# A change to a kernel

A Trainium2 kernel in raw Bass. Each change is traced through the code before it is run; then its result is given, and at the end why.

## The inputs

From the reference program:

~~~python
D_MODEL = 1024
BATCH = 1
SEQ = 1024
DEPTH = 1
CHUNK = 64
D_MLSTM = D_MODEL // 2
D_POOL = D_MODEL - D_MLSTM
N_HEADS = 4
HEAD_DIM = D_MLSTM // N_HEADS
CONV_WIDTH = 4
POOL_WINDOWS = (2, 4, 8, 16)
N_POOL_GROUPS = len(POOL_WINDOWS)
POOL_GROUP_DIM = D_POOL // N_POOL_GROUPS
N_EXPERT_GROUPS = 4
EXPERTS_PER_GROUP = 8
N_EXPERTS = N_EXPERT_GROUPS * EXPERTS_PER_GROUP
TOP_K = 2
D_EXPERT = D_MODEL // 2
MOE_BLOCK = 128
EPS = 1e-6
COL_U = 0
COL_V = COL_U + D_MLSTM
COL_O = COL_V + D_MLSTM
COL_I = COL_O + D_MLSTM
COL_F = COL_I + N_HEADS
COL_P = COL_F + N_HEADS
IN_COLS = COL_P + D_POOL
N_MIXERS = 3
N_HEADS_2 = 16
HEAD_DIM_2 = D_MODEL // N_HEADS_2
Q_BLOCK = 128
SG_CHUNK = 128
SG_WIDTH = D_MODEL
SG_GROUPS = 8
SG_GROUP_DIM = SG_WIDTH // SG_GROUPS
CONV_WIDTH_2 = 31
D_FF = 4 * D_MODEL
N_A = (DEPTH + 2) // N_MIXERS
N_B = (DEPTH + 1) // N_MIXERS
N_C = DEPTH // N_MIXERS
_drawn_inputs = setup_inputs
def setup_inputs(seed=0):
    out = dict(first_inputs(seed))
    for name, value in second_inputs(seed + 1).items():
        if name != "x":
            out[name + "_2"] = value
    return out
def setup_inputs(seed=0):
    import zlib
    import numpy as np
    out = dict(_drawn_inputs(seed))
    spreads = {}
    factors = {'b_igate': 200.0,
     'mlstm_norm_g': 3.845,
     'b_pool': 3.77,
     'b_router_group': 4.393,
     'b_router_expert': 4.141,
     'final_g': 2.733,
     'norm_mix_2': 7.982,
     'fox_q_norm_2': 8.0,
     'fox_k_norm_2': 8.0,
     'norm_mlp_2': 8.0}
    for name, (base, spread) in spreads.items():
        noise = np.random.default_rng([zlib.crc32(name.encode()), seed]).standard_normal(out[name].shape)
        drawn = base * np.exp(spread * noise) if base else spread * noise
        out[name] = jnp.asarray(drawn.astype(out[name].dtype))
    for name, factor in factors.items():
        out[name] = (out[name] * factor).astype(out[name].dtype)
    return out
~~~

## The kernel

This version passes the check below. Parts that the changes do not touch are left out, as marked.

~~~python
from contextlib import ExitStack
import concourse.bass as bass
from concourse import mybir
F32 = mybir.dt.float32
F32R = mybir.dt.float32r
I32 = mybir.dt.int32
U32 = mybir.dt.uint32
BF16 = mybir.dt.bfloat16
ALU = mybir.AluOpType
ACT = mybir.ActivationFunctionType
X = mybir.AxisListType.X
P = 128
S = 1024
D = 1024
TT = S // P
KT = D // P
# ... lines 17 to 24 left out
NE = 32
EG = 4
EPG = NE // EG
NG = EG + NE
# ... lines 29 to 31 left out
MAXB = S * 2 // P + NE
HF = 16
DH = 64
PAIRS = HF // 2
FF = 4096
FB = FF // HALF
def build(nc, a, out):
    top = ExitStack()
    with top:
        def sbuf(ctx, name, shape, dt=F32):
            return ctx.enter_context(nc.sbuf_tensor(name, shape, dt))
# ... lines 43 to 52 left out
        psum = top.enter_context(nc.psum_tensor("psum", [P, 8, HALF], F32))
        bank = [psum[:, i, :] for i in range(8)]
# ... lines 55 to 79 left out
def mixer(nc, a, sbuf, sem, psum, bank, ident, ones, mhalf, mods, x1_dram, normed_dram, moe_dram, rows_dram, chosen):
# ... lines 81 to 85 left out
    with ExitStack() as ctx:
# ... lines 87 to 113 left out
        wr = sbuf(ctx, "w_router", [P, KT, NG])
        br = sbuf(ctx, "b_router", [1, NG])
# ... lines 116 to 138 left out
        s_ma, s_ms, s_me, s_mw = [sem("m_" + n) for n in ("acc", "sums", "row", "stored")]
        s_x = [sem(f"y_x{n}") for n in range(4)]
        s_sq, s_e, s_rs, s_sc, s_h, s_tr, s_hh, s_hl = [sem("y_" + n) for n in
            ("square", "eps", "rstd", "scaled", "h", "turned", "h_high", "h_low")]
# ... lines 143 to 148 left out
        r_z, r_abs, r_ln, r_ch, r_exp, r_st, r_tr, r_pk = [sem("g_" + n) for n in
            ("mask", "abs", "log", "chain", "exp", "stored", "turned", "columns")]
# ... lines 151 to 172 left out
        d_x, d_x1, d_xn = [[sem(f"d_{n}{u}") for u in range(2)] for n in ("x", "x1", "normed")]
# ... lines 174 to 177 left out
        c_den, c_rc, c_sq, c_se, c_rs, c_cf, c_hn, c_h, c_t1, c_y, c_bp = [sem("r_" + n) for n in
            ("den", "recip", "square", "eps", "rstd", "factor", "hn", "turned", "gated", "y", "skip")]
        n_x1, n_sq, n_e, n_rs, n_sc, n_xn, n_tr, n_ht, n_lg, n_lc, n_gain, n_ch = [sem("norm_" + n) for n in
            ("x1", "square", "eps", "rstd", "scaled", "normed", "turned", "hT", "logits", "copied", "gain", "choice")]
        tiles = ([("u", m, m * P) for m in range(HM)] + [("g", 0, 3 * DM)] + [("o", m, 2 * DM + m * P) for m in range(HM)] +
                 [("p", m, 3 * DM + 2 * HM + m * P) for m in range(HM)] + [("v", m, DM + m * P) for m in range(HM)])
        NT = len(tiles)
        first = {kind: [t[0] for t in tiles].index(kind) for kind in "ugpvo"}
        groups = [(0, 0), (1, 0), (0, 1), (1, 1)] + [(n, hf) for n in range(2, NT) for hf in range(2)]
# ... lines 187 to 189 left out
        quota = [8, 4, 4, 4, 4] + [7] * (NT - 5)
        until = [min(NP, sum(quota[:n + 1])) for n in range(NT)]
        summed_in = [max(2, next(n for n in range(NT) if until[n] >= KT * (b + 1)) + 1) for b in range(len(later))]
# ... lines 193 to 202 left out
        with nc.Block() as block:
            @block.sync
            def _(sp):
# ... lines 206 to 223 left out
                def piece(j):
                    b, k = divmod(j, KT)
# ... lines 226 to 260 left out
                for n in range(NT):
                    if n + 2 < NT:
                        weights(n + 2)
                    if n == 0:
# ... lines 265 to 270 left out
                        sp.dma_start(wr[:, :, EG:NG], a["w_router_expert"][0].rearrange("(p k) n -> p k n", k=KT)).then_inc(d_router, 16)
                        sp.dma_start(br[:, 0:EG], a["b_router_group"]).then_inc(d_router, 16)
                        sp.dma_start(br[:, EG:NG], a["b_router_expert"]).then_inc(d_router, 16)
# ... lines 274 to 293 left out
                sp.wait_ge(s_lo, NT - 1)
# ... lines 295 to 301 left out
                sp.wait_ge(s_lo, NT)
# ... lines 303 to 329 left out
            def _(pool):
# ... lines 331 to 342 left out
                for t in range(TT):
# ... lines 344 to 346 left out
                    pool.tensor_tensor(stat[:, t, 1:2], stat[:, t, 0:1], mhalf[:], ALU.pow).then_inc(s_rs, 1)
# ... lines 348 to 405 left out
                pool.wait_ge(ev, 2 * NT)
                for i in range(TT + 2):
# ... lines 408 to 410 left out
                    if n >= 0:
# ... lines 412 to 414 left out
                        pool.tensor_tensor(stat[:, n, 1:2], stat[:, n, 0:1], mhalf[:], ALU.pow).then_inc(n_rs, 1)
                    if i < TT:
# ... lines 417 to 423 left out
                        pool.tensor_tensor(cst[:, 4, :], cst[:, 3, :], mhalf[:].to_broadcast([P, HM]), ALU.pow).then_inc(c_rs, 1)
# ... lines 425 to 429 left out
            def _(act):
# ... lines 431 to 436 left out
                def square(t):
                    act.wait_ge(s_x[t % 4], 16 * (t // 4 + 1))
                    if t >= 1:
                        act.wait_ge(s_sq, t)
                    act.activation(sq[:], xr[:, t % 4, :], ACT.Square, accum_out=stat[:, t, 0:1]).then_inc(s_sq, 1)
# ... lines 442 to 451 left out
                def evac(n, hf):
# ... lines 453 to 463 left out
                    elif kind == "p":
                        ins = act.activation(pp[:, m, at], src, ACT.Copy)
                    elif kind == "o":
# ... lines 467 to 485 left out
                for t in range(4):
                    square(t)
# ... lines 488 to 491 left out
                for t in range(TT):
                    h_high(t)
                    if t + 4 < TT:
                        square(t + 4)
# ... lines 496 to 503 left out
                for n in range(2, NT):
# ... lines 505 to 507 left out
                    if n >= NT - 2:
                        for hf in range(2):
                            pool_out(2 * (n - NT + 2), hf)
                    evac(n, 0)
                    if n >= NT - 2:
                        for hf in range(2):
                            pool_out(2 * (n - NT + 2) + 1, hf)
                    evac(n, 1)
                    if n + 2 < NT:
# ... lines 517 to 551 left out
                act.wait_ge(mm, 2 * NT)
# ... lines 553 to 613 left out
            def _(dve):
# ... lines 615 to 624 left out
                def piece(j):
                    b, k = divmod(j, KT)
# ... lines 627 to 709 left out
                for n in range(NT):
# ... lines 711 to 718 left out
                    if n + 2 < NT:
# ... lines 720 to 753 left out
                dve.wait_ge(mm, 2 * NT)
                out_low(0)
                for i in range(TT + 3):
# ... lines 757 to 802 left out
                    if 0 <= lg < TT:
                        dve.wait_ge(n_lg, lg + 1)
                        dve.tensor_copy(gl8[:, lg, 0:EG], bank[7][:, 0:EG]).then_inc(n_lc, 1)
                        dve.tensor_copy(lg_row[:], bank[7][:, EG:NG]).then_inc(n_lc, 1)
# ... lines 807 to 851 left out
            def _(pe):
# ... lines 853 to 909 left out
                for n in range(2, NT):
                    pe.wait_ge(s_lo, n + 1)
                    for hf in range(2):
                        pe.wait_ge(ev, place[n - 2, hf])
                        product(n, hf)
                        if n >= NT - 3 and 0 <= 2 * (n - NT + 3) + hf - 1 < HM:
                            pool_product(2 * (n - NT + 3) + hf - 1)
# ... lines 917 to 947 left out
                def out_product(ks, mark):
                    for k in ks:
# ... lines 950 to 953 left out
                    if mark is not None:
# ... lines 955 to 959 left out
                pe.wait_ge(ev, 2 * NT)
                pe.wait_ge(s_sl, HM)
                for i in range(TT + 3):
# ... lines 963 to 989 left out
                    if 0 <= lg < TT:
# ... lines 991 to 993 left out
                        for k in range(KT):
                            pe.matmul(bank[7][:, 0:NG], hTt[:, k, :], wr[:, k, :], start=(k == 0), stop=False)
                        pe.matmul(bank[7][:, 0:NG], ones[0:1, :], br[:], start=False, stop=True).then_inc(n_lg, 1)
# ... lines 997 to 1036 left out
def moe(nc, a, sbuf, sem, psum, bank, ident, ones, mhalf, mods, x1_dram, normed_dram, moe_dram, x2_out, chosen):
    gl8, gm8, em8, oh, mem, io = chosen
    with ExitStack() as ctx:
# ... lines 1040 to 1042 left out
        slots = sbuf(ctx, "slots", [P, MAXB + 1], I32)
# ... lines 1044 to 1054 left out
        with ExitStack() as c2:
# ... lines 1056 to 1102 left out
            t_c, t_cm, t_rk, t_ch, t_bt, t_be, t_np, t_row, t_oh, t_sl, t_st, t_go, t_ex, t_x1, t_tob = [sem("t_" + n) for n in
                ("consts", "before_mask", "ranks", "chain", "experts_turned", "block_experts", "pairs", "rows", "onehots", "slots", "slots_ready", "gate_in", "exps", "residual", "block_tokens")]
# ... lines 1105 to 1133 left out
            with nc.Block() as block:
# ... lines 1135 to 1170 left out
                def _(pool):
# ... lines 1172 to 1182 left out
                    pool.memset(slots[:, MAXB:MAXB + 1], 0).then_inc(t_c, 1)
# ... lines 1184 to 1186 left out
                    for m in range(3):
# ... lines 1188 to 1190 left out
                        pool.tensor_copy(idx[:, m % 2:m % 2 + 1], slots[:, m:m + 1]).then_inc(s_ix, 1)
# ... lines 1192 to 1194 left out
                    def gather(n, u, left):
                        if left >= 2:
                            v = 1 - u
                            pool.wait_ge(s_tr, n + 2)
                            pool.tensor_copy(idx[:, v:v + 1], slots[:, bass.ds(n + 3, 1)]).then_inc(s_ix, 1)
# ... lines 1200 to 1207 left out
                def _(pe):
# ... lines 1209 to 1213 left out
                    def project(b, s, par):
                        w = (wh[:, par].rearrange("p (k n) -> p k n", k=KT), wl[:, par].rearrange("p (k n) -> p k n", k=KT))
                        for k in range(KT):
                            if k % 4 == 0:
                                pe.wait_ge(s_wl, s * 2 + (k // 4 + 1))
                            ins = split_mm(pe, b, (hTh[:, k, :], hTl[:, k, :]), (w[0][:, k, :], w[1][:, k, :]), k == 0, k == KT - 1)
                            if k % 4 == 3:
                                ins.then_inc(s_us, 1)
# ... lines 1222 to 1247 left out
                    project(bank[2], 0, 0)
                    project(bank[3], 1, 1)
# ... lines 1250 to 1254 left out
                    def products(n, u, left):
                        if left >= 1:
                            pe.wait_ge(s_hl, n + 2)
                            pe.wait_ge(s_gg, n + 1)
                            project(bank[2], gate_at(n + 1), u)
                            project(bank[3], up_at(n + 1), 1 - u)
# ... lines 1261 to 1323 left out
                def _(dve):
# ... lines 1325 to 1372 left out
                    dve.tensor_copy(slots[:, 0:MAXB], bank[3][:, 0:MAXB]).then_inc(t_sl, 1)
# ... lines 1374 to 1399 left out
        with ExitStack() as c2:
# ... lines 1401 to 1407 left out
            s_fg, s_a, s_b, s_m, s_y, s_sq, s_e, s_rs, s_o = [sem("e_" + n) for n in ("gain", "first", "second", "gated", "residual", "square", "eps", "rstd", "out")]
            s_g = [[sem(f"e_gather{k}{u}") for u in range(4)] for k in range(2)]
            s_st = [sem("e_store0"), sem("e_store1")]
            with nc.Block() as block:
                @block.sync
                def _(sp):
                    sp.dma_start(fg[:], a["final_g"].rearrange("(o n) -> o n", o=1).to_broadcast([P, D])).then_inc(s_fg, 16)
                    sp.dma_start(grow[:], mods[GATE_F:GATE_F + 1, :].to_broadcast([P, D])).then_inc(s_fg, 16)
                    for t in range(TT):
                        sp.wait_ge(s_o, t + 1)
# ... lines 1418 to 1421 left out
                def _(pool):
                    def root(t):
                        pool.wait_ge(s_sq, t + 1)
                        pool.tensor_scalar(stat[:, t, 0:1], stat[:, t, 0:1], 1.0 / D, EPS, ALU.mult, ALU.add).then_inc(s_e, 1)
                        pool.wait_ge(s_e, t + 1)
                        pool.tensor_tensor(stat[:, t, 1:2], stat[:, t, 0:1], mhalf[:], ALU.pow).then_inc(s_rs, 1)
                    for t in range(TT):
# ... lines 1429 to 1434 left out
                        if t >= 3:
                            root(t - 3)
                    for t in range(TT - 3, TT):
                        root(t)
                @block.scalar
                def _(act):
                    def square(t):
                        act.wait_ge(s_y, t + 1)
                        if t >= 1:
                            act.wait_ge(s_sq, t)
                        act.activation(sq[:], x1[:, t, :], ACT.Square, accum_out=stat[:, t, 0:1]).then_inc(s_sq, 1)
                    for t in range(TT):
# ... lines 1447 to 1450 left out
                        if t >= 1:
                            square(t - 1)
                    square(TT - 1)
                @block.vector
                def _(dve):
                    def close(t):
# ... lines 1457 to 1459 left out
                        dve.scalar_tensor_tensor(xo[:, t % 2, :], x1[:, t, :], stat[:, t, 1:2], fg[:], ALU.mult, ALU.mult).then_inc(s_o, 1)
# ... lines 1461 to 1479 left out
def norm_turn(nc, ctx, tag, sbuf, sem, psum, ident, mhalf, gain_row, mods, scale_at, shift_at, hTh, hTl, src, src_dram, ahead=None):
# ... lines 1481 to 1487 left out
    s_sq, s_e, s_rs, s_sc, s_xn, s_tr, s_hi, s_lo, s_rows, s_gain = [sem(tag + "_" + n) for n in
        ("square", "eps", "rstd", "scaled", "normed", "turned", "high", "low", "mod_rows", "gain")]
# ... lines 1490 to 1492 left out
    with nc.Block() as block:
        @block.sync
        def _(sp):
# ... lines 1496 to 1500 left out
            if src_dram is not None:
# ... lines 1502 to 1507 left out
        def _(act):
# ... lines 1509 to 1511 left out
            for t in range(TT):
                if src_dram is not None:
# ... lines 1514 to 1522 left out
        def _(pool):
            for t in range(TT):
# ... lines 1525 to 1527 left out
                pool.tensor_tensor(stat[:, t, 1:2], stat[:, t, 0:1], mhalf[:], ALU.pow).then_inc(s_rs, 1)
        @block.vector
        def _(dve):
            def normed(t):
                dve.wait_ge(s_rs, t + 1)
                if t >= 2:
                    dve.wait_ge(s_tr, t - 1)
                dve.scalar_tensor_tensor(xn[:, t % 2, :], src[:, t % ring, :], stat[:, t, 1:2], gain[:], ALU.mult, ALU.mult).then_inc(s_sc, 1)
                dve.wait_ge(s_sc, t + 1)
                dve.tensor_tensor(xn[:, t % 2, :], xn[:, t % 2, :], shift[:], ALU.add).then_inc(s_xn, 1)
# ... lines 1538 to 1543 left out
            normed(0)
            for t in range(TT):
                if t + 1 < TT:
                    normed(t + 1)
# ... lines 1548 to 1557 left out
def attention(nc, a, sbuf, sem, psum, bank, ident, ones, mhalf, mods, x2_dram, f_dram, o_dram):
    w_pk = a["fox_w_in_2"][0].rearrange("(p k) n -> p k n", k=KT)
    with ExitStack() as outer:
# ... lines 1561 to 1613 left out
        with ExitStack() as c2:
            W3 = 3 * P
            QUADS = TT // 2
            NG = PAIRS * 2 * QUADS
            NT = PAIRS * TT
            NB = NT // 2
# ... lines 1620 to 1639 left out
            mone = sbuf(c2, "minus_one", [P, 1])
            mn = sbuf(c2, "row_min", [P, 4])
            rs = sbuf(c2, "row_sum", [P, 4])
            rows = (slice(0, DH), slice(DH, P))
            s_gain, s_gn, s_c = sem("a_gain"), sem("a_gain_scaled"), sem("a_consts")
            s_w, s_wh, s_wl = sem("a_w_loaded"), sem("a_w_high"), sem("a_w_low")
            s_pj, s_raw, s_vh, s_vl = sem("a_projected"), sem("a_qk_rows"), sem("a_v_high"), sem("a_v_low")
            s_sq, s_ss, s_e, s_rq, s_qn = sem("a_square"), sem("a_sums"), sem("a_eps"), sem("a_rstd"), sem("a_qk_normed")
            s_lg, s_add, s_ex, s_rc, s_p = sem("a_logits"), sem("a_forgotten"), sem("a_exp"), sem("a_recip"), sem("a_probs")
# ... lines 1649 to 1662 stand in the diff
            def probs(n, u):
                g = n % QUADS
                buf = po_ if g % 2 else pe_
# ... lines 1666 to 1673 stand in the diff
                    def weights(m):
                        i, c = divmod(m, 2)
                        if m >= 1:
                            sp.wait_ge(s_wl, m)
                        for g in range(3):
                            sp.dma_start(w[:, :, g * P:(g + 1) * P], w_pk[:, 4 * c:4 * c + 4, g * D + i * P:g * D + (i + 1) * P]).then_inc(s_w, 16)
# ... lines 1680 to 1692 left out
                    for i in range(PAIRS):
                        if i + 1 < PAIRS:
                            forget(i + 1, 0)
                            forget(i + 1, 1)
                        for m in (2 * i + 5, 2 * i + 6):
                            if m < 2 * PAIRS:
                                weights(m)
                        sp.wait_ge(s_o, 8 * i + 8)
                        sp.dma_start(o_dram[i * P:(i + 1) * P, :], o[:]).then_inc(s_st, 16)
                    sp.wait_ge(s_st, 16 * PAIRS)
                @block.gpsimd
                def _(pool):
                    pool.memset(cf[:], 0.0).then_inc(s_c, 1)
                    pool.memset(mone[:], -1.0).then_inc(s_c, 1)
                    pool.memset(kl[:].bitcast(F32), 0.0).then_inc(s_c, 1)
                    pool.tensor_copy(idb[:], ident[:]).then_inc(s_c, 1)
                    pool.wait_ge(s_c, 4)
                    pool.affine_select(out=cf[:], in_=cf[:], compare_op=ALU.is_ge, fill=-NEG, base=0,
                                       pattern=[[-1, P]], channel_multiplier=1).then_inc(s_c, 1)
# ... lines 1712 to 1739 stand in the diff
                        for k in ks:
                            if k == 0 and q >= 1:
                                pe.wait_ge(s_raw, q)
                                pe.wait_ge(s_vl, q)
                            if k % 4 == 0:
                                pe.wait_ge(s_wl, 2 * i + k // 4 + 1)
                            ins = split_mm(pe, bank[4][:, 0:W3], (hTh[:, k, at], hTl[:, k, at]), (wh[:, k, :], wl[:, k, :]), k == 0, k == KT - 1)
                            if k % 4 == 3:
                                ins.then_inc(s_pj, 1)
                    def logits(n, u):
                        if not 0 <= n < NG:
                            return
                        i, h, g = where(n)
                        t, j = 2 * g + u, 2 * n + u
                        b = 2 * (j % 2)
                        if u == 0:
                            pe.wait_ge(s_hi, z_batch[4 * i + g] + 1)
                            pe.wait_ge(s_lo, z_batch[4 * i + g] + 1)
                        if j >= 2:
                            pe.wait_ge(s_add, j - 1)
                        width = (t + 1) * P
                        at = slice(t * P, width)
                        for c in range(0, width, HALF):
                            m = min(HALF, width - c)
                            pe.matmul(bank[b + c // HALF][:, 0:m], qs[:, i % 2, h, at], kh[:, i % 2, h, c:c + m], start=True, stop=False)
# ... lines 1765 to 1770 stand in the diff
                            pe.wait_ge(s_hi, z - 1)
                            pe.wait_ge(s_lo, z - 1)
                        if b == 0:
                            pe.wait_ge(s_p, 2 * n + 2)
                        for s in (2 * b, 2 * b + 1):
                            for u in range(2):
                                if s > 2 * g + u:
                                    continue
                                at = (s % 2) * 2 * P + (u * P if s <= 2 * g else 0)
# ... lines 1780 to 1790 stand in the diff
                            if s <= 2 * g:
                                out_, at = bank[7][:, half:half + 2 * P], slice((s % 2) * 2 * P, (s % 2 + 1) * 2 * P)
                            else:
                                out_, at = bank[7][:, half + P:half + 2 * P], slice(2 * P, 3 * P)
                            pe.matmul(out_, v, pTh[:, y % 2, at], start=s == 0, stop=False)
# ... lines 1796 to 1801 stand in the diff
                            pe.wait_ge(s_lo, z - 1)
                        pe.wait_ge(s_qn, m + 1)
                        for x in range(2):
# ... lines 1805 to 1830 stand in the diff
                        i, c = divmod(m, 2)
                        act.wait_ge(s_w, 48 * (m + 1))
# ... lines 1833 to 1844 stand in the diff
                        if y >= 2:
# ... lines 1846 to 1859 stand in the diff
                            act.wait_ge(s_t, z_batch[q // 2 - 2] + 1)
                        act.activation(qk[:, q % 4, :], bank[4][:, 0:2 * P], ACT.Copy).then_inc(s_raw, 1)
# ... lines 1862 to 1872 stand in the diff
                        src = bank[5 + z % 2]
                        act.wait_ge(s_t, z + 1)
                        for h in range(2):
                            act.activation(qs[rows[h], i % 2, h, at], src[rows[h], 0:2 * P], ACT.Copy, scale=gq[rows[h], 2:3])
                            act.activation(kh[rows[h], i % 2, h, at], src[rows[h], 2 * P:HALF], ACT.Copy, scale=gq[rows[h], 1:2])
                            ins = act.activation(kh[rows[1 - h], i % 2, h, at], src[rows[h], 2 * P:HALF], ACT.Copy, scale=gq[rows[h], 1:2])
                        ins.then_inc(s_hi, 1)
# ... lines 1880 to 1916 stand in the diff
                            dve.wait_ge(s_f[h], 16 * (i + 1))
                        if n >= 2 and u == 0:
                            dve.wait_ge(s_t, z_block[n - 2, (n - 2) % QUADS] + 1)
                        dve.wait_ge(s_lg, j + 1)
                        b = 2 * (j % 2)
# ... lines 1922 to 1953 stand in the diff
                        src = bank[5 + z % 2]
                        dve.wait_ge(s_hi, z + 1)
                        for h in range(2):
                            dve.scalar_tensor_tensor(qs[rows[1 - h], i % 2, h, at], src[rows[h], 0:2 * P], gq[rows[h], 2:3],
                                                     qs[rows[h], i % 2, h, at].bitcast(F32), ALU.mult, ALU.subtract)
                            ins = dve.scalar_tensor_tensor(kl[rows[h], i % 2, h, at], src[rows[h], 2 * P:HALF], gq[rows[h], 1:2],
                                                           kh[rows[h], i % 2, h, at].bitcast(F32), ALU.mult, ALU.subtract)
                        ins.then_inc(s_lo, 1)
                    dve.wait_ge(s_gain, 64)
                    dve.tensor_scalar(gq[:, 2:3], gq[:, 0:1], -DH ** -0.5, None, ALU.mult).then_inc(s_gn, 1)
# ... lines 1964 to 1994 stand in the diff
        hi = {m: sbuf(c2, "fox_out_" + m + "_high", [P, KT, S], F32R) for m in ("o", "w")}
        lo = {m: sbuf(c2, "fox_out_" + m + "_low", [P, KT, S], F32R) for m in ("o", "w")}
        mix = sbuf(c2, "fox_mix", [P, 2, HALF])
        grow = sbuf(c2, "fox_gate_row", [P, D])
        src = {"o": o_dram.rearrange("(k p) n -> p k n", p=P), "w": a["fox_w_out_2"][0].rearrange("(k p) n -> p k n", p=P)}
        s_ld = {m: [sem("p_load_" + m + "0"), sem("p_load_" + m + "1")] for m in ld}
        s_x, s_hi, s_lo, s_m, s_g, s_r = [sem("p_" + n) for n in ("x2", "high", "low", "mm", "gated", "residual")]
        with nc.Block() as block:
# ... lines 2003 to 2018 left out
            def _(pe):
                def product(j, b, k):
                    t, hf = divmod(j, 2)
# ... lines 2022 to 2035 left out
            def _(dve):
# ... lines 2037 to 2041 left out
                for j in range(2 * TT):
                    t, hf = divmod(j, 2)
# ... lines 2044 to 2050 left out
def mlp(nc, a, sbuf, sem, psum, bank, ident, ones, mhalf, mods, x3, hTh, hTl, out):
    W = 2 * P
    NB = FF // W
    NO = 2 * TT
    with ExitStack() as c2:
# ... lines 2056 to 2077 left out
        s_h, s_rl, s_sq, s_gh, s_gl, s_o, s_r = [sem("h_" + n) for n in ("hidden", "relu", "squared", "g_high", "g_low", "out", "residual")]
        groups = [(0, 0), (1, 0), (0, 1), (1, 1)]
        def over_blocks(eng, body):
            with eng.Fori(0, NB // 2 - 1) as i:
                for u in range(2):
                    body(i * 2 + u, u, False)
            for u in range(2):
                body(NB - 2 + u, u, u == 1)
        with nc.Block() as block:
            @block.sync
            def _(sp):
# ... lines 2089 to 2098 left out
                for t in range(TT):
                    sp.wait_ge(s_r, (NB - 1) * NO + 2 * t + 2 + 4)
# ... lines 2101 to 2103 left out
            def _(pe):
                pe.sem_inc(s_h, 1)
                pe.sem_inc(s_o, 1)
                def products(n, u, last):
# ... lines 2108 to 2116 left out
                    for j in range(NO):
                        t, hf = divmod(j, 2)
# ... lines 2119 to 2126 left out
                        ins.then_inc(s_o, 1)
                over_blocks(pe, products)
            @block.scalar
            def _(act):
# ... lines 2131 to 2134 left out
                def step(n, u, last):
                    act.wait_ge(s_w2s, n + 1)
                    act.wait_ge(s_o, n * NO + 1)
# ... lines 2138 to 2152 left out
            def _(dve):
# ... lines 2154 to 2161 left out
                def step(n, u, last):
# ... lines 2163 to 2176 left out
                    for j in range(NO):
                        t, hf = divmod(j, 2)
# ... lines 2179 to 2181 left out
                        dve.wait_ge(s_o, n * NO + j + 2)
# ... lines 2183 to 2201 left out
~~~

## The check

Each version is built for the chip and then run in the instruction-level simulator with its race detector on. The run must end, and the outputs must be finite and agree with the reference within bounds. A version can fail by a data race, a semaphore race, a deadlock, NaN or inf, wrong values, a read of memory that it has not written, or a refusal by the build. The simulator fills memory that was never written with NaN and refuses most reads of bytes that still belong to an earlier tile. The race detector takes semaphore waits and drains, with what follows from them, as order. Queue order serves between TensorE's matmuls and transposes, except in the row-tile case below; on another engine it does not order a compute instruction's write after an earlier compute instruction's read, whatever the distance. It also counts as data races, when nothing orders them, two engines on one PSUM bank and 32-partition quadrant, reads included; two matmuls from different row tiles of one tiling mode into one bank and quadrant; and two Pool instructions in which different Q7 cores both read or both write the same 16 partitions, the cores being counted from each operand's start partition. A wait on an engine's compute instruction covers its earlier compute instructions. Most reads of SBUF or PSUM bytes last written under another tensor's name are refused, padding included.

## Change 1, to the kernel above

~~~diff
--- before.py
+++ after.py
@@ -1649,14 +1649,22 @@
             s_t, s_hi, s_lo, s_pv = sem("a_turned"), sem("a_turned_high"), sem("a_turned_low"), sem("a_pv")
             s_oc, s_o, s_st = sem("a_out_copied"), sem("a_out_added"), sem("a_out_stored")
             s_f = [sem("a_F0"), sem("a_F1")]
-            slots = range(-TT, NG)
+            heads = range(-TT, NG + QUADS, QUADS)
             z_block, z_batch, y_block = {}, {}, {}
-            for n in slots:
-                for b in range(n % QUADS + 1 if n >= 0 else 0):
+            def number(n, blocks):
+                for b in range(blocks if 0 <= n < NG else 0):
                     y_block[n, b] = len(y_block)
                     z_block[n, b] = len(z_block) + len(z_batch)
-                if n % 2 == 0 and 0 <= (n + 6) // 2 < NB:
-                    z_batch[(n + 6) // 2] = len(z_block) + len(z_batch)
+            def number_batch(m):
+                if 0 <= m < NB:
+                    z_batch[m] = len(z_block) + len(z_batch)
+            for n in heads:
+                number(n - 1, 4)
+                number(n, 1)
+                number_batch(n // 2 + 3)
+                number(n + 1, 2)
+                number(n + 2, 3)
+                number_batch(n // 2 + 4)
             def where(n):
                 i, r = divmod(n, 2 * QUADS)
                 return i, r // QUADS, r % QUADS
@@ -1666,8 +1674,6 @@
                 width = (2 * g + 1 + u) * P
                 start = 0 if u == 0 else (7 * P if g % 2 else 5 * P)
                 return buf[:, start:start + width]
-            def batch_in(n):
-                return (n + 6) // 2 if n % 2 == 0 and 0 <= (n + 6) // 2 < NB else None
             with nc.Block() as block:
                 @block.sync
                 def _(sp):
@@ -1712,28 +1718,33 @@
                     pool.wait_ge(s_c, 5)
                     pool.tensor_copy(cm[:], cf[:]).then_inc(s_c, 1)
                     def root(m):
+                        if not 0 <= m < NB:
+                            return
                         pool.wait_ge(s_ss, m + 1)
                         pool.tensor_scalar(ss[:, m % 2, :], ss[:, m % 2, :], 1.0 / DH, EPS, ALU.mult, ALU.add).then_inc(s_e, 1)
                         pool.wait_ge(s_e, m + 1)
                         pool.tensor_tensor(ss[:, m % 2, :], ss[:, m % 2, :], mhalf[:].to_broadcast([P, 8]), ALU.pow).then_inc(s_rq, 1)
-                    def share(j):
-                        n, u = divmod(j, 2)
-                        pool.wait_ge(s_ex, j + 1)
-                        pool.tensor_tensor(rs[:, j % 4:j % 4 + 1], rs[:, j % 4:j % 4 + 1], mone[:], ALU.pow).then_inc(s_rc, 1)
-                        pool.wait_ge(s_rc, j + 1)
-                        pool.tensor_scalar(probs(n, u), probs(n, u), rs[:, j % 4:j % 4 + 1], None, ALU.mult).then_inc(s_p, 1)
-                    for n in slots:
-                        if batch_in(n) is not None:
-                            root(batch_in(n))
-                        if 0 <= n + 1 < NG:
-                            for u in range(2):
-                                share(2 * (n + 1) + u)
+                    def share(n):
+                        if not 0 <= n < NG:
+                            return
+                        for u in range(2):
+                            j = 2 * n + u
+                            pool.wait_ge(s_ex, j + 1)
+                            pool.tensor_tensor(rs[:, j % 4:j % 4 + 1], rs[:, j % 4:j % 4 + 1], mone[:], ALU.pow).then_inc(s_rc, 1)
+                            pool.wait_ge(s_rc, j + 1)
+                            pool.tensor_scalar(probs(n, u), probs(n, u), rs[:, j % 4:j % 4 + 1], None, ALU.mult).then_inc(s_p, 1)
+                    for n in heads:
+                        share(n)
+                        root(n // 2 + 3)
+                        share(n + 1)
+                        share(n + 2)
+                        root(n // 2 + 4)
+                        share(n + 3)
                 @block.tensor
                 def _(pe):
                     pe.wait_ge(s_c, 6)
-                    def project(n, ks):
-                        q = n + TT
-                        if q >= NT:
+                    def project(q, ks):
+                        if not 0 <= q < NT:
                             return
                         i, t = divmod(q, TT)
                         at = slice(t * P, (t + 1) * P)
@@ -1765,6 +1776,8 @@
                             pe.matmul(bank[b + c // HALF][:, 0:m], qs[:, i % 2, h, at], kl[:, i % 2, h, c:c + m], start=False, stop=c + m < width)
                         pe.matmul(bank[b + c // HALF][:, m - P:m], idb[:], cm[:], start=False, stop=True).then_inc(s_lg, 1)
                     def turn_probs(n, b):
+                        if not 0 <= n < NG:
+                            return
                         i, h, g = where(n)
                         z = z_block[n, b]
                         if z >= 2:
@@ -1780,11 +1793,13 @@
                                 ins = pe.transpose(bank[5 + z % 2][:, at:at + P], probs(n, u)[:, s * P:(s + 1) * P], ident[:])
                         ins.then_inc(s_t, 1)
                     def weigh(n, b):
+                        if not 0 <= n < NG:
+                            return
                         i, h, g = where(n)
                         y = y_block[n, b]
                         half = (n % 2) * 2 * P
-                        if b == 0 and n >= 2:
-                            pe.wait_ge(s_o, n - 1)
+                        if b == 0 and n >= 1:
+                            pe.wait_ge(s_o, n)
                         pe.wait_ge(s_lo, z_block[n, b] + 1)
                         for s in (2 * b, 2 * b + 1):
                             v = va[:, i % 2, s, 2 * DH * h:2 * DH * (h + 1)]
@@ -1796,6 +1811,8 @@
                             ins = pe.matmul(out_, v, pTl[:, y % 2, at], start=False, stop=s == 2 * g + 1)
                         ins.then_inc(s_pv, 1)
                     def turn_batch(m):
+                        if not 0 <= m < NB:
+                            return
                         z = z_batch[m]
                         if z >= 2:
                             pe.wait_ge(s_hi, z - 1)
@@ -1805,26 +1822,43 @@
                             for u in range(2):
                                 ins = pe.transpose(bank[5 + z % 2][:, (2 * x + u) * P:(2 * x + u + 1) * P], qk[:, 2 * (m % 2) + u, x * P:(x + 1) * P], ident[:])
                         ins.then_inc(s_t, 1)
-                    for n in slots:
+                    for n in heads:
+                        logits(n, 0)
+                        logits(n, 1)
+                        weigh(n - 2, 1)
+                        weigh(n - 2, 2)
+                        project(n + 7, range(0, 6))
+                        turn_probs(n - 1, 0)
+                        turn_probs(n - 1, 1)
+                        project(n + 7, range(6, KT))
+                        turn_probs(n - 1, 2)
+                        weigh(n - 1, 0)
+                        turn_probs(n - 1, 3)
+                        weigh(n - 1, 1)
                         logits(n + 1, 0)
-                        project(n, (0, 1))
                         logits(n + 1, 1)
-                        project(n, (2, 3))
-                        if n >= 0:
-                            g = n % QUADS
-                            turn_probs(n, 0)
-                            project(n, (4,))
-                            for b in range(g + 1):
-                                if b < g:
-                                    turn_probs(n, b + 1)
-                                    project(n, (5 + b,))
-                                elif g < 3:
-                                    project(n, range(5 + g, KT))
-                                weigh(n, b)
-                        else:
-                            project(n, range(4, KT))
-                        if batch_in(n) is not None:
-                            turn_batch(batch_in(n))
+                        turn_probs(n, 0)
+                        weigh(n - 1, 2)
+                        weigh(n - 1, 3)
+                        project(n + 8, range(KT))
+                        logits(n + 2, 0)
+                        weigh(n, 0)
+                        turn_batch(n // 2 + 3)
+                        logits(n + 2, 1)
+                        project(n + 9, range(KT))
+                        turn_probs(n + 1, 0)
+                        turn_probs(n + 1, 1)
+                        logits(n + 3, 0)
+                        logits(n + 3, 1)
+                        project(n + 10, range(0, 4))
+                        weigh(n + 1, 0)
+                        weigh(n + 1, 1)
+                        turn_probs(n + 2, 0)
+                        turn_probs(n + 2, 1)
+                        project(n + 10, range(4, KT))
+                        turn_probs(n + 2, 2)
+                        weigh(n + 2, 0)
+                        turn_batch(n // 2 + 4)
                 @block.scalar
                 def _(act):
                     def high_weights(m):
@@ -1833,12 +1867,16 @@
                         if i >= 1:
                             act.wait_ge(s_pj, 2 * (TT * i - 1) + c + 1)
                         act.activation(wh[:, 4 * c:4 * c + 4, :], w[:], ACT.Copy).then_inc(s_wh, 1)
-                    def exp(j):
-                        n, u = divmod(j, 2)
+                    def exp(n, u):
+                        if not 0 <= n < NG:
+                            return
+                        j = 2 * n + u
                         act.wait_ge(s_add, j + 1)
                         act.activation(probs(n, u), probs(n, u), ACT.Exp, scale=-1.0, bias=mn[:, j % 4:j % 4 + 1],
                                        accum_out=rs[:, j % 4:j % 4 + 1]).then_inc(s_ex, 1)
                     def high_probs(n, b):
+                        if not 0 <= n < NG:
+                            return
                         z, y = z_block[n, b], y_block[n, b]
                         width = HALF if b < n % QUADS else 3 * P
                         act.wait_ge(s_t, z + 1)
@@ -1846,14 +1884,17 @@
                             act.wait_ge(s_pv, y - 1)
                         act.activation(pTh[:, y % 2, 0:width], bank[5 + z % 2][:, 0:width], ACT.Copy).then_inc(s_hi, 1)
                     def copy_out(n):
+                        if not 0 <= n < NG:
+                            return
                         i, h, g = where(n)
                         act.wait_ge(s_pv, y_block[n, g] + 1)
                         if g == 0 and h == 0 and i >= 1:
                             act.wait_ge(s_st, 16 * i)
                         half = (n % 2) * 2 * P
                         act.activation(o[rows[h], 2 * g * P:2 * (g + 1) * P], bank[7][rows[1 - h], half:half + 2 * P], ACT.Copy).then_inc(s_oc, 1)
-                    def rows_out(n):
-                        q = n + TT
+                    def rows_out(q):
+                        if not 0 <= q < NT:
+                            return
                         i, t = divmod(q, TT)
                         act.wait_ge(s_pj, 2 * q + 2)
                         if q >= 4:
@@ -1862,11 +1903,15 @@
                         act.activation(va[:, i % 2, t, :].rearrange("p (a d) -> p a d", d=DH)[:, 0:4:3, :],
                                        bank[4][:, 2 * P:W3].rearrange("p (h d) -> p h d", d=DH), ACT.Copy).then_inc(s_vh, 1)
                     def square(m):
+                        if not 0 <= m < NB:
+                            return
                         act.wait_ge(s_raw, 2 * m + 2)
                         if m >= 1:
                             act.wait_ge(s_ss, m)
                         act.activation(sq[:], qk[:, 2 * (m % 2):2 * (m % 2) + 2, :], ACT.Square).then_inc(s_sq, 1)
                     def high_batch(m):
+                        if not 0 <= m < NB:
+                            return
                         i, c = divmod(m, 4)
                         z = z_batch[m]
                         at = slice(2 * c * P, 2 * (c + 1) * P)
@@ -1880,37 +1925,52 @@
                     high_weights(0)
                     high_weights(1)
                     act.wait_ge(s_gn, 1)
-                    for n in slots:
-                        if batch_in(n - 1) is not None:
-                            high_batch(batch_in(n - 1))
-                        if n >= 1:
-                            copy_out(n - 1)
-                        if 0 <= n + 1 < NG:
-                            exp(2 * n + 2)
-                        if n >= 0:
-                            high_probs(n, 0)
-                        if n % TT == TT - 1 and n // TT + 2 < PAIRS:
-                            high_weights(2 * (n // TT + 2))
-                        if 0 <= n + 1 < NG:
-                            exp(2 * n + 3)
-                        if n >= 0:
-                            for b in range(1, n % QUADS + 1):
-                                high_probs(n, b)
-                        if n + TT < NT:
-                            rows_out(n)
-                            if n % 2 == 1:
-                                square((n + 7) // 2)
-                        if n % TT == TT - 1 and n // TT + 2 < PAIRS:
-                            high_weights(2 * (n // TT + 2) + 1)
-                    copy_out(NG - 1)
+                    for n in heads:
+                        fresh = n % TT == 0 and 0 <= n and n // TT + 1 < PAIRS
+                        if fresh:
+                            high_weights(2 * (n // TT + 1))
+                        exp(n, 0)
+                        exp(n, 1)
+                        copy_out(n - 2)
+                        high_probs(n - 1, 0)
+                        high_probs(n - 1, 1)
+                        high_probs(n - 1, 2)
+                        high_probs(n - 1, 3)
+                        rows_out(n + 7)
+                        if fresh:
+                            high_weights(2 * (n // TT + 1) + 1)
+                        square(n // 2 + 3)
+                        high_probs(n, 0)
+                        exp(n + 1, 0)
+                        copy_out(n - 1)
+                        exp(n + 1, 1)
+                        rows_out(n + 8)
+                        high_batch(n // 2 + 3)
+                        exp(n + 2, 0)
+                        exp(n + 2, 1)
+                        rows_out(n + 9)
+                        high_probs(n + 1, 0)
+                        high_probs(n + 1, 1)
+                        square(n // 2 + 4)
+                        copy_out(n)
+                        exp(n + 3, 0)
+                        copy_out(n + 1)
+                        high_probs(n + 2, 0)
+                        high_probs(n + 2, 1)
+                        exp(n + 3, 1)
+                        rows_out(n + 10)
+                        high_probs(n + 2, 2)
+                        high_batch(n // 2 + 4)
                 @block.vector
                 def _(dve):
                     def low_weights(m):
                         c = m % 2
                         dve.wait_ge(s_wh, m + 1)
                         dve.tensor_tensor(wl[:, 4 * c:4 * c + 4, :], w[:], wh[:, 4 * c:4 * c + 4, :].bitcast(F32), ALU.subtract).then_inc(s_wl, 1)
-                    def forgotten(j):
-                        n, u = divmod(j, 2)
+                    def forgotten(n, u):
+                        if not 0 <= n < NG:
+                            return
+                        j = 2 * n + u
                         i, h, g = where(n)
                         width = (2 * g + u + 1) * P
                         if u == 0 and g == 0:
@@ -1922,32 +1982,43 @@
                         dve.tensor_tensor_reduce(probs(n, u), psum[:, b:b + 2, :].rearrange("p b n -> p (b n)")[:, 0:width], F[:, h, 0:width],
                                                  1.0, -NEG, ALU.add, ALU.min, mn[:, j % 4:j % 4 + 1]).then_inc(s_add, 1)
                     def low_probs(n, b):
+                        if not 0 <= n < NG:
+                            return
                         z, y = z_block[n, b], y_block[n, b]
                         width = HALF if b < n % QUADS else 3 * P
                         dve.wait_ge(s_hi, z + 1)
                         dve.tensor_tensor(pTl[:, y % 2, 0:width], bank[5 + z % 2][:, 0:width], pTh[:, y % 2, 0:width].bitcast(F32), ALU.subtract).then_inc(s_lo, 1)
                     def add_out(n):
+                        if not 0 <= n < NG:
+                            return
                         i, h, g = where(n)
                         at = slice(2 * g * P, 2 * (g + 1) * P)
                         half = (n % 2) * 2 * P
                         dve.wait_ge(s_oc, n + 1)
                         dve.tensor_tensor(o[rows[h], at], o[rows[h], at], bank[7][rows[h], half:half + 2 * P], ALU.add).then_inc(s_o, 1)
-                    def v_low(n):
-                        q = n + TT
+                    def v_low(q):
+                        if not 0 <= q < NT:
+                            return
                         i, t = divmod(q, TT)
                         dve.wait_ge(s_vh, q + 1)
                         v = va[:, i % 2, t, :].rearrange("p (a d) -> p a d", d=DH)
                         dve.tensor_tensor(v[:, 1:3, :], bank[4][:, 2 * P:W3].rearrange("p (h d) -> p h d", d=DH), v[:, 0:4:3, :].bitcast(F32), ALU.subtract).then_inc(s_vl, 1)
                     def sums(m):
+                        if not 0 <= m < NB:
+                            return
                         dve.wait_ge(s_sq, m + 1)
                         if m >= 2:
                             dve.wait_ge(s_qn, m - 1)
                         dve.tensor_reduce(ss[:, m % 2, :], sq[:].rearrange("p t (x d) -> p (t x) d", d=DH), X, ALU.add).then_inc(s_ss, 1)
                     def normed(m):
+                        if not 0 <= m < NB:
+                            return
                         dve.wait_ge(s_rq, m + 1)
                         at = qk[:, 2 * (m % 2):2 * (m % 2) + 2, :].rearrange("p t (x d) -> p (t x) d", d=DH)
                         dve.tensor_tensor(at, at, ss[:, m % 2, :].unsqueeze(2).to_broadcast([P, 8, DH]), ALU.mult).then_inc(s_qn, 1)
                     def low_batch(m):
+                        if not 0 <= m < NB:
+                            return
                         i, c = divmod(m, 4)
                         z = z_batch[m]
                         at = slice(2 * c * P, 2 * (c + 1) * P)
@@ -1964,31 +2035,44 @@
                     dve.wait_ge(s_gn, 1)
                     low_weights(0)
                     low_weights(1)
-                    for n in slots:
-                        if 0 <= n + 1 < NG:
-                            forgotten(2 * n + 2)
-                        if batch_in(n - 1) is not None:
-                            low_batch(batch_in(n - 1))
-                        if n >= 1:
-                            add_out(n - 1)
-                        if batch_in(n) is not None:
-                            sums(batch_in(n))
-                        if n >= 0:
-                            low_probs(n, 0)
-                        if n % TT == TT - 1 and n // TT + 2 < PAIRS:
-                            low_weights(2 * (n // TT + 2))
-                        if 0 <= n + 1 < NG:
-                            forgotten(2 * n + 3)
-                        if batch_in(n) is not None:
-                            normed(batch_in(n))
-                        if n >= 0:
-                            for b in range(1, n % QUADS + 1):
-                                low_probs(n, b)
-                        if n + TT < NT:
-                            v_low(n)
-                        if n % TT == TT - 1 and n // TT + 2 < PAIRS:
-                            low_weights(2 * (n // TT + 2) + 1)
-                    add_out(NG - 1)
+                    for n in heads:
+                        fresh = n % TT == 0 and 0 <= n and n // TT + 1 < PAIRS
+                        forgotten(n, 0)
+                        forgotten(n, 1)
+                        low_batch(n // 2 + 2)
+                        if fresh:
+                            low_weights(2 * (n // TT + 1))
+                        add_out(n - 2)
+                        low_probs(n - 1, 0)
+                        low_probs(n - 1, 1)
+                        low_probs(n - 1, 2)
+                        low_probs(n - 1, 3)
+                        v_low(n + 7)
+                        if fresh:
+                            low_weights(2 * (n // TT + 1) + 1)
+                        sums(n // 2 + 3)
+                        forgotten(n + 1, 0)
+                        forgotten(n + 1, 1)
+                        low_probs(n, 0)
+                        add_out(n - 1)
+                        normed(n // 2 + 3)
+                        v_low(n + 8)
+                        forgotten(n + 2, 0)
+                        forgotten(n + 2, 1)
+                        low_batch(n // 2 + 3)
+                        v_low(n + 9)
+                        low_probs(n + 1, 0)
+                        forgotten(n + 3, 0)
+                        add_out(n)
+                        low_probs(n + 1, 1)
+                        sums(n // 2 + 4)
+                        forgotten(n + 3, 1)
+                        add_out(n + 1)
+                        low_probs(n + 2, 0)
+                        low_probs(n + 2, 1)
+                        normed(n // 2 + 4)
+                        low_probs(n + 2, 2)
+                        v_low(n + 10)
 def fox_out(nc, a, sbuf, sem, psum, bank, ident, ones, mhalf, mods, x2_dram, o_dram, x3):
     with ExitStack() as c2:
         ld = {m: sbuf(c2, "fox_out_" + m, [P, 2, S]) for m in ("o", "w")}
~~~

### Trace

1. The hunks, in order.
- Numbering: `heads` (-8, -4, ..., 64) replaces `slots`. `z_block`, `z_batch` and `y_block` are filled in a new order, and `batch_in` goes.
- Pool: `root` gets a guard, `share` now takes n, and the loop order changes (`ss`, `rs`, probs; s_ex, s_rc, s_p, s_e, s_rq).
- PE: `project` takes q. The turn and weigh functions get guards, and `weigh` waits `s_o, n` from n >= 1. A new order is written out over banks 0-7.
- ACT: guards, and a new order of `exp`, `high_probs`, `copy_out`, `rows_out`, `square`, `high_batch`, `high_weights`.
- DVE: guards, and a new order of the matching functions.
- Shapes and allocations are unchanged.

2. Ranges. PAIRS = 8, QUADS = 4, NG = 64, NT = 64, NB = 32. Head n projects q = n+7..n+10: head -8 gives 0,1,2, head -4 gives 3..6, head 56 gives 63. Batches are n/2+3 and n/2+4: head -8 gives 0, head -4 gives 1,2, head 0 gives 3,4, head 56 gives 31. Groups 62 and 63 are finished in head 64 by `weigh(n - 2, ...)`, `weigh(n - 1, ...)`, `copy_out(n - 2)`, `copy_out(n - 1)` and the two `add_out`. Nothing is dropped or doubled.

3. Do the counts match issue order? The numbering gives (n-1: 0..3), (n,0), batch n/2+3, (n+1: 0,1), (n+2: 0..2), batch n/2+4. PE turns in that order and ACT evacuates in it. DVE does so too, except that the last batch is written as `low_batch(n // 2 + 2)` in the next head, still before `low_probs(n - 1, 0)`. The weigh order is (n-2: 1,2), (n-1: 0..3), (n,0), (n+1: 0,1), (n+2,0), equal to y order across heads. All counts are monotonic and have one incrementing engine each.

4. Banks 5 and 6. Turn z waits s_hi and s_lo >= z-1, so z-2 is evacuated by both engines. DVE reads only after `s_hi, z + 1`. `pTh` slot y%2 is guarded by `s_pv, y - 1`, and `pTl` inherits that through s_hi.

5. Bank 7: could PE write one half while ACT or DVE reads the other? `low_probs(n, 0)` now precedes `add_out(n - 1)` on DVE, so the s_lo wait no longer covers that read. The new `pe.wait_ge(s_o, n)` does: it needs add_out 0..n-1, and each add waits `s_oc`, so copy_out is covered as well. The Trainium skill's PSUM page makes two engines on one bank and quadrant a collision, reads included, and this wait excludes it. The group-by-group weigh order on PE keeps a new group's start from clearing bits of an open one.

6. Can that wait hang? Four cases:
- weigh(n-1,0) needs add_out(n-2), which stands before low_probs(n-1,0).
- weigh(n,0) needs copy_out(n-1), after exp(n+1,0). That exp needs logits(n+1,0), issued earlier on PE, and the copy needs weigh(n-1,3), also earlier.
- weigh(n+1,0) needs add_out(n), after forgotten(n+3,0). logits(n+3,0) is already issued. copy_out(n) follows high_probs(n+1,1), whose s_pv need is weigh(n,0), and square(n/2+4), whose rows n+8 and n+9 are projected.
- weigh(n+2,0) needs copy_out(n+1), after weigh(n+1,1), issued before turn_probs(n+2,0).
All are satisfied by earlier instructions.

7. Other cross waits in a middle head, n = 8. logits(8,0) wants s_add >= 15, from group 7 in head 4. turn(7,1) wants batch 6 lowered: DVE reaches `low_batch(6)` after forgotten(8,0) and (8,1), whose logits are issued. high_probs(7,2) wants weigh(7,0), issued before turn(7,3). turn_batch(7) wants normed(7), which needs square(7) after rows_out(15), whose project closes before turn(7,2); Pool runs share(8), then root(7). project(17) wants rows_out(16) and v_low(16), both ahead of forgotten(10,0) and exp(10,0). turn(9,1) wants low_batch(7), after forgotten(10,1), with logits(10,1) issued before project(17). project(18) wants v_low(17), right after low_batch(7). turn(10,2) wants low(10,0), after forgotten(11,1), again issued. turn_batch(8) wants normed(8), which follows low(10,1). No cycle appears.

8. Weights. At head 8 ACT begins with `high_weights(4)`, waiting s_pj >= 2*15+1 = 31. PE reaches project(15, 0..5) after logits(8) and weigh(6,1..2), which depend only on head 4 work, and k = 3 gives 31. high_weights(5) waits 32, met by project(15, 6..7) issued before turn(7,2), and it stands after rows_out(15). project(16) then needs s_wl 5 and 6, both written by DVE. On sync, weights(5) waits s_wl 5, weights(6) waits s_wl 6, then s_o 8 and the store; copy_out(8) waits s_st 16 late in head 8, after low_weights(5) and add_out(7). At head 0, forgotten(0,0) still precedes low_weights(2), as before. The `forget` body and the sync prelude are left out, but their possible dependencies on group progress keep the order of j.

9. Is `va` overwritten under its readers? Pair 2's q = 16 takes slot 0, tile 0, in head 8, and the last reader is weigh(7,3). project(16) is issued after it, and rows_out(16) waits `s_pj, 2 * q + 2`. The TensorE page says matmuls complete in program order, so the wait covers weigh(7,3). Readiness: weigh(11,3) needs q = 15, and v_low(15) in head 8 precedes low_probs(11,3) on DVE, which PE waits on. For pair 0, v_low(7) in head 0 precedes low_probs(3,3) in head 4.

10. `qs`, `kh`, `kl`: batch 8 takes slot 0 at the end of head 8, while pair 0's logits ended with n = 7. high_batch waits s_t from a later PE instruction. For arrival, logits(11,0) needs batch 7 and is issued after turn_batch(7); high_batch(7) and low_batch(7) precede exp(10,0) and forgotten(11,0). Batch 3 for logits(3,0) in head 0 is the same case.

11. `qk` ring of four: rows_out(n+8) and (n+9) wait batch n/2+2, turned at the end of the previous head; rows_out(n+10) waits n/2+3, turned in this head before project(n+9). `sq` is guarded by `s_ss, m`, and `ss` by `s_qn, m - 1`.

12. Probs: does forgotten(n,0) overwrite buffers still in use? It waits the last turn of n-2, which itself followed `s_p`. That chain also covers `mn` and `rs`, reused after four j. forgotten(n+3,0) waits turn(n+1,1), issued before logits(n+3,0).

13. Edges. turn_batch(0) has z = 0 and skips its s_hi and s_lo waits. `where` and the dictionaries are reached only behind guards. In the last heads absent batches merely shift z-2: turn(63,1) then needs (62,2), lowered in head 60. `fresh` holds for n = 0, 8, ..., 48, giving weights for pairs 1..7.

14. Bank 4: the split project(n+7) is interleaved only with work on other banks. Each project's k = 0 waits s_raw and s_vl at q, and v_low reads after s_vh, so the three engines stay apart.

15. Weighing: no fault was found on the printed lines. The riskiest access is weigh's write into bank 7 beside the previous group's reads, closed by `pe.wait_ge(s_o, n)`. Remaining doubt lies in the unseen sync prelude and in the length of the interleave. The forecast is a pass.

Verdict before the run: it passes the check (chance of passing: 90 in 100).

### Result

The version passed the check. It also gave the right result on a Trainium2 chip.

## Why change 1 passed

A near version failed with a data race:

~~~text
PsumBankConflict: PSUM bank conflict (core 0): Activation READ(psum) and the earlier PE WRITE(psum) both use PSUM bank 7, partitions 64-95, and nothing orders them: the earlier instruction is PE instruction #5208 and engine Activation is only synchronized with PE instructions through #5195.
Prior Instruction I-7708 :  PE Matmult out=[dt.float32@psum_set+3968:[[4096, 128], [1, 128]]] in=[dt.float32r@probsT_low_set+256:[[1024, 128], [1, 128]], dt.float32r@v_high_low_set+768:[[4096, 128], [1, 128]]] start_tensor_calc=False stop_tensor_calc=True tile_size=(128, 128) tile_position=(0, 0)  update:S[a_pv]++1
[cut]
~~~

From that version to this one (the hunks that bear on the fault; 3 others are left out):

~~~diff
--- before.py
+++ after.py
@@ -1799,6 +1799,6 @@
                         y = y_block[n, b]
                         half = (n % 2) * 2 * P
-                        if b == 0 and n >= 2:
-                            pe.wait_ge(s_o, n - 1)
+                        if b == 0 and n >= 1:
+                            pe.wait_ge(s_o, n)
                         pe.wait_ge(s_lo, z_block[n, b] + 1)
                         for s in (2 * b, 2 * b + 1):
@@ -1933,27 +1932,27 @@
                         exp(n, 0)
                         exp(n, 1)
+                        copy_out(n - 2)
                         high_probs(n - 1, 0)
                         high_probs(n - 1, 1)
-                        rows_out(n + 7)
-                        square(n // 2 + 3)
                         high_probs(n - 1, 2)
                         high_probs(n - 1, 3)
+                        rows_out(n + 7)
                         if fresh:
                             high_weights(2 * (n // TT + 1) + 1)
-                        copy_out(n - 2)
+                        square(n // 2 + 3)
+                        high_probs(n, 0)
                         exp(n + 1, 0)
+                        copy_out(n - 1)
                         exp(n + 1, 1)
-                        high_probs(n, 0)
                         rows_out(n + 8)
-                        copy_out(n - 1)
                         high_batch(n // 2 + 3)
                         exp(n + 2, 0)
                         exp(n + 2, 1)
+                        rows_out(n + 9)
                         high_probs(n + 1, 0)
                         high_probs(n + 1, 1)
-                        rows_out(n + 9)
                         square(n // 2 + 4)
+                        copy_out(n)
                         exp(n + 3, 0)
-                        copy_out(n)
                         copy_out(n + 1)
                         high_probs(n + 2, 0)
@@ -2041,38 +2040,38 @@
                         forgotten(n, 0)
                         forgotten(n, 1)
-                        low_probs(n - 2, 2)
                         low_batch(n // 2 + 2)
                         if fresh:
                             low_weights(2 * (n // TT + 1))
+                        add_out(n - 2)
                         low_probs(n - 1, 0)
                         low_probs(n - 1, 1)
-                        v_low(n + 7)
-                        sums(n // 2 + 3)
                         low_probs(n - 1, 2)
                         low_probs(n - 1, 3)
+                        v_low(n + 7)
+                        if fresh:
+                            low_weights(2 * (n // TT + 1) + 1)
+                        sums(n // 2 + 3)
                         forgotten(n + 1, 0)
                         forgotten(n + 1, 1)
+                        low_probs(n, 0)
+                        add_out(n - 1)
                         normed(n // 2 + 3)
-                        if fresh:
-                            low_weights(2 * (n // TT + 1) + 1)
-                        low_probs(n, 0)
-                        add_out(n - 2)
                         v_low(n + 8)
                         forgotten(n + 2, 0)
-                        add_out(n - 1)
                         forgotten(n + 2, 1)
                         low_batch(n // 2 + 3)
+                        v_low(n + 9)
                         low_probs(n + 1, 0)
+                        forgotten(n + 3, 0)
+                        add_out(n)
                         low_probs(n + 1, 1)
-                        v_low(n + 9)
-                        forgotten(n + 3, 0)
                         sums(n // 2 + 4)
                         forgotten(n + 3, 1)
-                        add_out(n)
+                        add_out(n + 1)
                         low_probs(n + 2, 0)
+                        low_probs(n + 2, 1)
                         normed(n // 2 + 4)
-                        low_probs(n + 2, 1)
+                        low_probs(n + 2, 2)
                         v_low(n + 10)
-                        add_out(n + 1)
 def fox_out(nc, a, sbuf, sem, psum, bank, ident, ones, mhalf, mods, x2_dram, o_dram, x3):
     with ExitStack() as c2:
~~~

The easiest place to break is bank 7, which alternate groups share by halves. PE may write one half while ACT's `copy_out` or DVE's `add_out` still reads the other. The PSUM page and the check both forbid two engines on one bank and quadrant, reads included, whatever the columns.

In the old loop `add_out(n-1)` preceded `low_probs(n, 0)` on DVE, so `weigh`'s s_lo wait covered both readers. The new order puts `low_probs(n, 0)` ahead of `add_out(n - 1)`, and `low_probs(n + 1, 0)` ahead of `add_out(n)`. Now `pe.wait_ge(s_o, n)` requires `add_out(n-1)`, which itself waited for `copy_out(n-1)` through s_oc.

The near version waited only for `s_o, n - 1`, and only from n >= 2. Its message names the last matmul of a weigh with g = 1, h = 0: output column 384 of bank 7, V tile 3. The ACT read on partitions 64-95 is, very likely, `copy_out` of the preceding group. There `copy_out(n)` followed `exp(n + 3, 0)`, which orders ACT after `logits(n+3, 0)`. The five matmuls of `logits(n+3, 1)` and the eight of the two weighs make 13, which equals 5208 - 5195 if nothing else stood between them. The near version's PE order is not printed, and change 1 has `project(n + 10, range(0, 4))` there, so this count is only suggestive. Nothing made that weigh wait for the copy.

The trace in hindsight. The forecast was right. Step 5 decided it: it found the s_lo cover lost by the new DVE order and named the s_o wait that replaces it; step 6 showed that the stronger wait can be met.

Step 9 is false in "the last reader is weigh(7,3)" for slot 0, tile 0. `weigh(n, b)` reads tiles 2b and 2b+1, so the last reader of tile 0 is weigh(7,0); (7,3) reads tiles 6 and 7. `project(16)` is issued after both, so the conclusion stands.

Step 8 rested partly on the left-out `forget` body and sync prelude. The passing run settles that doubt and the length of the interleave, and the chip run gave the right result too.

To carry over. When a reorder moves one engine's work past a read of a shared PSUM bank, recheck which reads the writer's existing waits still cover, counting readers of the other half. Where no other wait covers those reads, an off-by-one in the group count, or a guard that skips the first group with one before it, leaves the bank open.
